# A change to a kernel

A Trainium2 kernel in raw Bass. Each change is traced through the code before it is run; then its result is given, and at the end why.

## The inputs

From the reference program:

~~~python
D_MODEL = 1024
BATCH = 1
SEQ = 512
DEPTH = 2
GRID_W = 64
CTX_LEN = 256
N_HEADS_TOTAL = 16
HEAD_DIM = D_MODEL // N_HEADS_TOTAL
N_HEADS_A = 4
N_KV_A = 2
N_HEADS_B = 4
DIFF_DIM = HEAD_DIM // 2
N_HEADS_C = 4
N_KV_C = 2
N_HEADS_D = 4
MIX_WIDTH = (N_HEADS_A + N_HEADS_B + N_HEADS_C + N_HEADS_D) * HEAD_DIM
Q_BLOCK = 128
WINDOW = 128
NA_ROWS = 8
NA_COLS = 16
ROPE_BASE = 10000.0
N_EXPERTS = 16
D_EXPERT = 1024
CAPACITY_FACTOR = 2
EPS = 1e-6
NEG_INF = -1e30
PROJ_WIDTHS = (
    N_HEADS_A * HEAD_DIM, N_KV_A * HEAD_DIM, N_KV_A * HEAD_DIM,
    N_HEADS_B * HEAD_DIM, N_HEADS_B * HEAD_DIM, N_HEADS_B * HEAD_DIM,
    N_HEADS_C * HEAD_DIM, N_KV_C * HEAD_DIM, N_KV_C * HEAD_DIM,
    N_HEADS_D * HEAD_DIM, N_HEADS_D * HEAD_DIM, N_HEADS_D * HEAD_DIM,
)
PROJ_DIM = sum(PROJ_WIDTHS)
SPLIT_POINTS = tuple(int(s) for s in np.cumsum(PROJ_WIDTHS)[:-1])
kernel_name = 'hybrid_dit_parallel_heads_ec_moe'
_drawn_inputs = setup_inputs
def setup_inputs(seed: int = 0) -> dict:
    key = jax.random.key(seed)
    ks = jax.random.split(key, 26)
    f32 = jnp.float32
    nrm = lambda k, shape, s: jax.random.normal(k, shape, f32) * s
    return {
        'x': nrm(ks[0], (BATCH, SEQ, D_MODEL), 1.0),
        'c': nrm(ks[1], (BATCH, D_MODEL), 1.0),
        'ctx': nrm(ks[2], (BATCH, CTX_LEN, D_MODEL), 1.0),
        'c_ctx': nrm(ks[3], (D_MODEL,), 1.0),
        'w_ada': nrm(ks[4], (DEPTH, D_MODEL, 6 * D_MODEL), 0.5 * D_MODEL ** -0.5),
        'b_ada': nrm(ks[5], (DEPTH, 6 * D_MODEL), 0.02),
        'g_pre_mix': 1.0 + nrm(ks[6], (DEPTH, D_MODEL), 0.05),
        'g_post_mix': 1.0 + nrm(ks[7], (DEPTH, D_MODEL), 0.05),
        'g_pre_ffn': 1.0 + nrm(ks[8], (DEPTH, D_MODEL), 0.05),
        'g_post_ffn': 1.0 + nrm(ks[9], (DEPTH, D_MODEL), 0.05),
        'w_in': nrm(ks[10], (DEPTH, D_MODEL, PROJ_DIM), D_MODEL ** -0.5),
        'w_out': nrm(ks[11], (DEPTH, MIX_WIDTH, D_MODEL), MIX_WIDTH ** -0.5),
        'q_gain_a': 1.0 + nrm(ks[12], (DEPTH, HEAD_DIM), 0.05),
        'k_gain_a': 1.0 + nrm(ks[13], (DEPTH, HEAD_DIM), 0.05),
        'lam_q1': nrm(ks[14], (DEPTH, DIFF_DIM), 0.1),
        'lam_k1': nrm(ks[15], (DEPTH, DIFF_DIM), 0.1),
        'lam_q2': nrm(ks[16], (DEPTH, DIFF_DIM), 0.1),
        'lam_k2': nrm(ks[17], (DEPTH, DIFF_DIM), 0.1),
        'subln_gain_b': 1.0 + nrm(ks[18], (DEPTH, HEAD_DIM), 0.05),
        'sink_c': nrm(ks[19], (DEPTH, N_HEADS_C), 0.5),
        'rpb_d': nrm(ks[20], (DEPTH, N_HEADS_D, 2 * NA_ROWS - 1, 2 * NA_COLS - 1), 0.5),
        'w_router': nrm(ks[21], (DEPTH, D_MODEL, N_EXPERTS), D_MODEL ** -0.5),
        'w_gate': nrm(ks[22], (DEPTH, N_EXPERTS, D_MODEL, D_EXPERT), D_MODEL ** -0.5),
        'w_up': nrm(ks[23], (DEPTH, N_EXPERTS, D_MODEL, D_EXPERT), D_MODEL ** -0.5),
        'w_down': nrm(ks[24], (DEPTH, N_EXPERTS, D_EXPERT, D_MODEL), D_EXPERT ** -0.5),
    }
def setup_inputs(seed=0):
    import zlib
    import numpy as np
    out = dict(_drawn_inputs(seed))
    spreads = {}
    factors = {'q_gain_a': 4.196, 'k_gain_a': 5.514, 'sink_c': 8.0}
    for name, (base, spread) in spreads.items():
        noise = np.random.default_rng([zlib.crc32(name.encode()), seed]).standard_normal(out[name].shape)
        drawn = base * np.exp(spread * noise) if base else spread * noise
        out[name] = jnp.asarray(drawn.astype(out[name].dtype))
    for name, factor in factors.items():
        out[name] = (out[name] * factor).astype(out[name].dtype)
    return out
~~~

## The kernel

This version passes the check below. Parts that the changes do not touch are left out, as marked.

~~~python
from contextlib import ExitStack
import math
import numpy as np
# ... lines 4 to 9 stand in the diff
AX_X = mybir.AxisListType.X
P = 128
D = 1024
KC = D // P
SEQ, CTX = 512, 256
NT, NC = (SEQ + CTX) // P, CTX // P
DEPTH = 2
HD = 64
GRID_W = 64
PROJ = 2560
NE = 16
# ... lines 21 to 23 left out
SCALE = HD ** -0.5
SCALE_B = (HD // 2) ** -0.5
# ... lines 26 to 36 stand in the diff
    return 0.8 - 0.6 * math.exp(-0.3 * l)
def rope_table():
    t = np.arange(SEQ)
    parts = []
    for dim in (HD, HD // 2):
        n = dim // 4
        inv = (np.float32(10000.0) ** (-np.arange(n, dtype=np.float32) / np.float32(n))).astype(np.float32)
        rows = (t // GRID_W).astype(np.float32)
        cols = (t % GRID_W).astype(np.float32)
        ang = np.concatenate([rows[:, None] * inv, cols[:, None] * inv], axis=-1).astype(np.float32)
        cos, sin = np.cos(ang), np.sin(ang)
# ... lines 48 to 108 stand in the diff
        for t in range(NT):
            for g in range(5):
                reads = not (g == 2 and l == DEPTH - 1 and t < NC)
# ... lines 112 to 122 left out
RAW_READ, P_LAST, SINKS = _counts()
# ... lines 124 to 127 left out
def hybrid_dit(nc, I, out, xn_dram, y_dram, rp_dram):
    with ExitStack() as ctx:
        def sb(name, shape, dt=F32):
            return ctx.enter_context(nc.sbuf_tensor(name, shape, dt))
        def sem(name):
            return ctx.enter_context(nc.semaphore(name))
        X = sb("X", [P, NT, D])
        ident = sb("ident", [P, P])
# ... lines 136 to 152 left out
        nlam = sb("nlam", [P, DEPTH])
        halfneg = sb("halfneg", [P, 8])
# ... lines 155 to 163 stand in the diff
                                **{x: s for x, s in zip(names[1:], shape[1:])})
            return v
        ada_ring = [at(80 + 16 * s, [KC, 512]) for s in range(3)]
        ada_row = [at(128 + 2 * s, [512], parts=2) for s in range(4)]
# ... lines 168 to 184 stand in the diff
        OT = [at(140 + 4 * s, [KC, P]) for s in range(2)]
        junk = at(148, [D])
        upd = at(152, [D])
# ... lines 188 to 193 stand in the diff
        hs = at(142, [D], parts=96)
        hsT = at(146, [KC, 96])
        sg = at(149, [2, 512], parts=96)
# ... lines 197 to 216 left out
        def pb(b, n=1):
            return ps[:, b:b + n, :].rearrange("p b n -> p (b n)")
# ... lines 219 to 236 left out
        s_prj = sem("s_prj")
        s_raw = sem("s_raw")
# ... lines 239 to 247 stand in the diff
        s_rpl = sem("s_rpl")
        s_bias = sem("s_bias")
        s_wout = sem("s_wout")
        s_sc = sem("s_sc")
        s_mx = sem("s_mx")
        s_ex = sem("s_ex")
# ... lines 254 to 289 left out
        s_w = [sem(f"s_w{s}") for s in range(RING)]
# ... lines 291 to 303 left out
        s_z = sem("s_z")
# ... lines 305 to 310 left out
        s_vlam = sem("s_vlam")
        s_ach = sem("s_ach")
# ... lines 313 to 318 stand in the diff
            return 0 if l < DEPTH - 1 else NC
        N_CLEAR = sum(NT - first_tile(l) for l in range(DEPTH))
        @block.sync
        def _(sp):
            def small(dst, src):
                sp.dma_start(dst, src).then_inc(s_in, 16)
# ... lines 325 to 329 left out
            def ada_load(n):
                if n >= 4:
                    sp.wait_ge(s_adat, n - 3)
# ... lines 333 to 361 left out
            for l in range(DEPTH):
                for t in range(NT - first_tile(l)):
                    sp.dma_start(y_dram[l][P * t:P * t + P, :], zero).then_inc(s_z, 16)
            for l in range(DEPTH):
                rows = LAYER_ROWS[l]
                if l == 0:
                    sp.wait_ge(s_z, 16 * N_CLEAR)
                sp.wait_ge(s_rpz, l + 1)
                sp.dma_start(rp[:, 48:79], I["rpb_d"][l].rearrange("h r c -> (h r) c")).then_inc(s_rpi, 16)
                sp.wait_ge(s_rpi, 16 * (l + 1))
                sp.dma_start(rp_dram[l].rearrange("c (r j) -> r c j", j=P),
                             rp.unsqueeze(1).broadcast_to([60, GRID_W, P])).then_inc(s_rpw, 16)
                sp.wait_ge(s_rpw, 16 * (l + 1))
                sp.wait_ge(s_prj, 5 * NT * (l + 1))
                for up in range(2):
                    for h in range(4):
# ... lines 378 to 384 stand in the diff
                wd = I["w_down"][l].rearrange("e (c p) n -> e p c n", p=P)
                def load_unit(e, part, slot):
                    if part < 4:
                        src = (wg, wu)[part % 2][e, :, :, 512 * (part // 2):512 * (part // 2) + 512]
                        dst = unit[slot].rearrange("p (c n) -> p c n", n=512)
                    else:
                        src = wd[e, :, 4 * (part - 4):4 * (part - 4) + 4, :]
# ... lines 392 to 409 stand in the diff
                        sp.dma_start(win[:, :, 512 * g:512 * g + 512],
                                     I["w_in"][l + 1].rearrange("(c p) n -> p c n", p=P)[:, :, 512 * g:512 * g + 512]
                                     ).then_inc(s_win[g], 16)
                sp.wait_ge(s_sct, 16 * NE * (l + 1))
                for n in rows:
                    t = ROW_TILES[n][1] - first_tile(l)
                    if n >= 2:
                        sp.wait_ge(s_yu, n - 1)
                    sp.dma_start(yrow[n % 2], y_dram[l][P * t:P * t + P, :]).then_inc(s_yl[n % 2], 16)
            for j, n in enumerate(LAYER_ROWS[DEPTH - 1]):
                sp.wait_ge(s_yu, n + 1)
                sp.dma_start(out[0, P * j:P * j + P, :], X[:, NC + j, :]).then_inc(s_out, 16)
            sp.wait_ge(s_out, 16 * (NT - NC))
        @block.gpsimd
        def _(pool):
            chain = [0]
            def link(ins):
                chain[0] += 1
                ins.then_inc(s_pch, 1)
                pool.wait_ge(s_pch, chain[0])
# ... lines 430 to 449 left out
            def inverse_root(dst, src, width, n_el, wait, done, value):
                pool.wait_ge(wait, value)
                link(pool.tensor_scalar(dst, src, 1.0 / width, EPS, ALU.mult, ALU.add))
                pool.tensor_tensor(dst, dst, halfneg[:, 0:n_el], ALU.pow).then_inc(done, 1)
            for l in range(DEPTH):
# ... lines 455 to 459 left out
                for t in range(NT):
                    n = NT * l + t
                    inverse_root(st[:, 8:14], st[:, 2:8], HD, 6, s_hss, s_hrs, n + 1)
# ... lines 463 to 468 stand in the diff
                        pool.wait_ge(s_on, n + 1)
                        inverse_root(st[:, 20:24], st[:, 16:20], HD, 4, s_bss, s_brs, n + 2)
# ... lines 471 to 477 left out
                M = 96 if l < DEPTH - 1 else CAP_X
# ... lines 479 to 508 left out
        def _(pe):
# ... lines 510 to 538 left out
            def gate_rows():
# ... lines 540 to 544 left out
                mm.then_inc(s_gm, 1)
                gate_no[0] += 1
            for l in range(DEPTH):
                def turn_rows(n):
                    pe.wait_ge(s_xn, n + 1)
                    if n:
                        pe.wait_ge(s_ht, n)
# ... lines 552 to 565 stand in the diff
                for t in range(NT):
                    n = NT * l + t
                    pe.wait_ge(s_ht, n + 1)
                    for g in range(5):
                        G = 5 * n + g
                        lo, hi = KV_SPAN[g] if only_kv(t) else (0, 512)
                        if t == 0:
                            pe.wait_ge(s_win[g], 16 * (l + 1))
                        if G >= 2:
                            pe.wait_ge(s_raw, G - 1)
                        for c in range(KC):
# ... lines 577 to 608 stand in the diff
                        src = Pb[(k - 1) % 4] if v["mixer"] == "B" else Pb[k % 4]
                        for j in range(v["nk"] // P):
                            mm = pe.transpose(pb(4 + j // 4)[:, P * (j % 4):P * (j % 4) + P], src[:, P * j:P * j + P], ident[:])
                        mm.then_inc(s_tn, 1)
                    for v in step["pv"]:
                        m = v["m"]
                        pe.wait_ge(s_ta, m + 1)
                        pe.wait_ge(s_tb, v["wide"])
                        if m >= 2:
# ... lines 618 to 624 stand in the diff
                for _ in range(2):
                    gate_rows()
                    pe.wait_ge(s_gb, gate_no[0])
                def turn_out(n):
                    t = ROW_TILES[n][1]
                    pe.wait_ge(s_on, n + 1)
                    if n:
                        pe.wait_ge(s_oc, n)
# ... lines 633 to 639 stand in the diff
                        turn_out(n + 1)
                    pe.wait_ge(s_oc, n + 1)
                    if n >= 2:
# ... lines 643 to 649 stand in the diff
                    pe.wait_ge(s_fxn, n + 1)
                    if n >= 2:
                        pe.wait_ge(s_fh, n - 1)
                        pe.wait_ge(s_fv, n - 1)
                    for c in range(KC):
                        mm = pe.transpose(pb(2 * (n % 2) + c // 4)[:, P * (c % 4):P * (c % 4) + P],
                                          fxn[n % 2][:, P * c:P * c + P], ident[:])
                    mm.then_inc(s_ft, 1)
                def turn_aff(n):
# ... lines 659 to 661 left out
                    pe.transpose(pb(6 + n % 2)[0:NE, 0:P], lg[:, n % 2, :], ident[:]).then_inc(s_lt, 1)
# ... lines 663 to 679 left out
                M = 96 if l < DEPTH - 1 else CAP_X
                pe.wait_ge(s_top, l + 1)
                pe.transpose(pb(4)[0:M, 0:NE], vals[:, 0:M], ident[0:NE, 0:NE])
                pe.transpose(pb(5)[0:M, 0:NE], idxf[:, 0:M], ident[0:NE, 0:NE]).then_inc(s_tt, 1)
                pe.wait_ge(s_tc, 2 * (l + 1))
                def turn_xe(e):
                    E = NE * l + e
                    pe.wait_ge(s_g[e % 2], 16 * (E // 2 + 1))
                    for half in range(2):
# ... lines 689 to 691 left out
                        for c in range(4 * half, 4 * half + 4):
                            mm = pe.transpose(pb(6 + half)[:, P * (c % 4):P * (c % 4) + M], xe[e % 2][0:M, P * c:P * c + P],
                                              ident[0:M, 0:M])
# ... lines 695 to 702 stand in the diff
                    if E:
                        pe.wait_ge(s_hs, 2 * (E - 1) + half + 1)
                    for c in range(KC):
                        mm = pe.matmul(pb(2 * half + part)[0:M, :], xeT[e % 2][:, c, 0:M], w[:, c, :],
                                       start=(c == 0), stop=(c == KC - 1))
                    mm.then_inc(s_wf, 1)
# ... lines 709 to 746 left out
        def _(act):
# ... lines 748 to 758 left out
            for l in range(DEPTH):
# ... lines 760 to 779 left out
                for t in range(NT):
                    n = NT * l + t
                    only_kv = l == DEPTH - 1 and t < NC
                    for g in range(5):
                        G = 5 * n + g
                        act.wait_ge(s_prj, G + 1)
                        if RAW_READ[G - 2] if G >= 2 else 0:
                            act.wait_ge(s_rawf, RAW_READ[G - 2])
                        for what, col, width, dst in GROUPS[g]:
                            if only_kv and what[0] == "q":
                                continue
                            src = pb(2 + G % 2)[:, col:col + width]
                            if what == "v":
                                ins = act.activation(V[:, t, dst:dst + width], src, ACT.Copy)
                            else:
                                ins = act.activation(raw[G % 2][:, col:col + width], src, ACT.Copy)
                        ins.then_inc(s_raw, 1)
                        if g == 1 and t + 1 < NT:
# ... lines 798 to 812 stand in the diff
                            act.activation(skx[:, k % 8:k % 8 + 1], sink8[:, l, u["h"]:u["h"] + 1], ACT.Exp,
                                           bias=nmx[:, k % 8:k % 8 + 1], scale=SCALE).then_inc(s_sk, 1)
                    for v in step["turn"]:
# ... lines 816 to 820 left out
                        act.activation(PT[m % 2][:, 0:w], pb(4)[:, 0:w], ACT.Copy).then_inc(s_ta, 1)
# ... lines 822 to 859 left out
                M = 96 if l < DEPTH - 1 else CAP_X
# ... lines 861 to 901 left out
        def _(dve):
            chain = [0]
            def link(ins):
                chain[0] += 1
                ins.then_inc(s_vch, 1)
                dve.wait_ge(s_vch, chain[0])
# ... lines 908 to 929 left out
            ins.then_inc(s_mod, 1)
# ... lines 931 to 936 left out
            dve.tensor_reduce(lams[:].rearrange("p l j -> p (l j)"), lamp[:].rearrange("p l j d -> p (l j) d"), AX_X,
                              ALU.add).then_inc(s_vlam, 1)
            dve.wait_ge(s_ach, 2)
            for l in range(DEPTH):
# ... lines 941 to 947 stand in the diff
                if q:
                    dve.wait_ge(s_gm, q)
                for c in range(KC):
                    ins = dve.tensor_scalar(diag[:, c, :], ident[:], gate[:, l, s, k, c:c + 1], None, ALU.mult)
                ins.then_inc(s_gd, 1)
                gate_no[0] += 1
            for l in range(DEPTH):
                rows = LAYER_ROWS[l]
                def normalise(n):
                    t = n - NT * l
                    dve.wait_ge(s_rs, n + 1)
# ... lines 959 to 1013 stand in the diff
                        if not work:
                            continue
                        dve.wait_ge(s_raw, G + 1)
                        r = raw[G % 2]
                        if g == 0:
                            lo = 256 if only_kv else 0
                            heads = slice(lo // HD, 6)
# ... lines 1021 to 1026 left out
                            dve.tensor_reduce(st[:, 2 + heads.start:8], n3, AX_X, ALU.add).then_inc(s_hss, 1)
# ... lines 1028 to 1030 left out
                            for j, (a, b) in enumerate(((0, 256), (256, 384))):
                                if a >= lo:
                                    v3 = tmp[0][:, a:b].rearrange("p (h d) -> p h d", d=HD)
                                    link(dve.tensor_tensor(v3, v3, qkgain[:, l, j, :].unsqueeze(1).broadcast_to(
# ... lines 1035 to 1060 stand in the diff
                            if u["right"]:
                                e = u["nk"]
                                link(dve.tensor_tensor(S[:, e - P:e], S[:, e - P:e], bandR[:], ALU.add))
# ... lines 1064 to 1068 left out
                        link(dve.tensor_reduce(nm, S[:, 0:u["nk"]], AX_X, ALU.max, negate=True))
                        if u["mixer"] == "C":
                            dve.tensor_scalar(nm, nm, nsink8[:, l, u["h"]:u["h"] + 1], SCALE, ALU.min, ALU.mult).then_inc(s_mx, 1)
# ... lines 1072 to 1081 stand in the diff
                        link(dve.tensor_tensor(rx[:, b:b + 1], rx[:, b:b + 1], nlam[:, l:l + 1], ALU.mult))
                        p0, p1 = Pb[(k - 1) % 4][:, 0:prev["nk"]], Pb[k % 4][:, 0:prev["nk"]]
                        link(dve.tensor_scalar(p1, p1, rx[:, b:b + 1], None, ALU.mult))
                        dve.scalar_tensor_tensor(p0, p0, rx[:, a:a + 1], p1, ALU.mult, ALU.add).then_inc(s_cb, 1)
                    for v in step["turn"]:
                        if v["nk"] > 512:
# ... lines 1088 to 1091 left out
                            dve.tensor_copy(PT[m % 2][:, 512:v["nk"]], pb(5)[:, 0:v["nk"] - 512]).then_inc(s_tb, 1)
# ... lines 1093 to 1184 left out
                M = 96 if l < DEPTH - 1 else CAP_X
# ... lines 1186 to 1228 left out
        return nc.dram_tensor(name, shape, F32, kind="Internal").ap()
# ... lines 1230 to 1235 left out
~~~

## The check

Each version is built for the chip and then run in the instruction-level simulator with its race detector on. The run must end, and the outputs must be finite and agree with the reference within bounds. A version can fail by a data race, a semaphore race, a deadlock, NaN or inf, wrong values, a read of memory that it has not written, or a refusal by the build. The simulator fills memory that was never written with NaN and refuses most reads of bytes that still belong to an earlier tile.

## Change 1, to the kernel above

~~~diff
--- before.py
+++ after.py
@@ -4,6 +4,7 @@
 import concourse.bass as bass
 from concourse import mybir
 F32 = mybir.dt.float32
+F32R = mybir.dt.float32r
 U32 = mybir.dt.uint32
 ALU = mybir.AluOpType
 ACT = mybir.ActivationFunctionType
@@ -26,11 +27,11 @@
 INV_SCALE = 1.0 / SCALE
 KiB = 256
 GROUPS = [
-    [("qa", 0, 256, 0), ("ka", 256, 128, 1024), ("v", 384, 128, 0)],
-    [("qb", 0, 256, 256), ("kb", 256, 256, 1152)],
+    [("qa", 0, 256, 0), ("ka", 256, 128, 0), ("v", 384, 128, 0)],
+    [("qb", 0, 256, 256), ("kb", 256, 256, 128)],
     [("v", 0, 256, 128), ("qc", 256, 256, 512)],
-    [("kc", 0, 128, 1408), ("v", 128, 128, 384), ("qd", 256, 256, 768)],
-    [("kd", 0, 256, 1536), ("v", 256, 256, 512)],
+    [("kc", 0, 128, 384), ("v", 128, 128, 384), ("qd", 256, 256, 768)],
+    [("kd", 0, 256, 512), ("v", 256, 256, 512)],
 ]
 KV_SPAN = [(256, 512), (256, 512), (0, 256), (0, 256), (0, 512)]
 def lam_init(l):
@@ -48,61 +49,71 @@
         parts += [np.repeat(cos, 2, axis=1), np.stack([-sin, sin], axis=-1).reshape(SEQ, dim)]
     return np.concatenate(parts, axis=1).astype(np.float32)
 def attention_plan():
-    scores, values = [], []
+    entries, scores, values, steps = [], [], [], []
+    turned = 0
+    def turn(l, t, x):
+        nonlocal turned
+        entries.append(dict(turn=True, l=l, t=t, mixer="ABCD"[x], x=x, no=turned, slot=len(entries),
+                            before=len(scores)))
+        turned += 1
+        part.append(entries[-1])
     for l in range(DEPTH):
-        for t in range(0 if l < DEPTH - 1 else NC, NT):
+        part = []
+        tiles = range(0 if l < DEPTH - 1 else NC, NT)
+        order = [(t, x) for t in tiles for x in range(4)]
+        turn(l, *order[0])
+        for at, (t, x) in enumerate(order):
             i = t - NC
-            for mixer in "ABCD":
-                for h in range(4):
-                    for c in range(2 if mixer == "B" else 1):
-                        u = dict(l=l, t=t, i=i, mixer=mixer, h=h, c=c, k=len(scores))
-                        if i < 0:
-                            u["segs"], u["vt"] = [(0, 0, 256)], [0, 1]
-                        elif mixer == "C":
-                            first, n = max(i - 1, 0), 3 if 0 < i < NT - NC - 1 else 2
-                            u["segs"] = [(0, 0, 256), (256, CTX + P * first, 256)]
-                            if n == 3:
-                                u["segs"].append((512, CTX + P * (first + 2), P))
-                            u["vt"] = [0, 1] + [NC + first + j for j in range(n)]
-                            u["left"] = i > 0
-                            u["right"] = i < NT - NC - 1
-                        else:
-                            u["segs"], u["vt"] = [(0, 0, 512), (512, 512, 256)], list(range(NT))
-                        u["nk"] = len(u["vt"]) * P
-                        if mixer in "AC":
-                            u["half"], u["qp"] = h // 2, (0 if mixer == "A" else 4) + h % 2
-                            u["kp"] = 0 if mixer == "A" else 3
-                            u["vcol"] = (0 if mixer == "A" else 384) + HD * (h // 2)
-                        else:
-                            u["half"], u["qp"] = h % 2, (2 if mixer == "B" else 6) + h // 2
-                            u["kp"] = (1 if mixer == "B" else 4) + h // 2
-                            u["vcol"] = (128 if mixer == "B" else 512) + HD * h
-                        u["ocol"] = 256 * "ABCD".index(mixer) + HD * h
-                        scores.append(u)
-                        if mixer != "B" or c == 1:
-                            u["m"] = len(values)
-                            values.append(u)
+            mixer = "ABCD"[x]
+            for h in range(4):
+                for c in range(2 if mixer == "B" else 1):
+                    u = dict(turn=False, l=l, t=t, i=i, mixer=mixer, h=h, c=c, k=len(scores), slot=len(entries),
+                             q=turned - 1)
+                    if i < 0:
+                        u["segs"], u["vt"] = [(0, 0, 256)], [0, 1]
+                    elif mixer == "C":
+                        first, n = max(i - 1, 0), 3 if 0 < i < NT - NC - 1 else 2
+                        u["segs"] = [(0, 0, 256), (256, CTX + P * first, 256)]
+                        if n == 3:
+                            u["segs"].append((512, CTX + P * (first + 2), P))
+                        u["vt"] = [0, 1] + [NC + first + j for j in range(n)]
+                        u["left"] = i > 0
+                        u["right"] = i < NT - NC - 1
+                    else:
+                        u["segs"], u["vt"] = [(0, 0, 512), (512, 512, 256)], list(range(NT))
+                    u["nk"] = len(u["vt"]) * P
+                    u["kv"] = (0, 2, 6, 8)[x] + (h // 2 if mixer in "AC" else h)
+                    u["ocol"] = 256 * x + HD * h
+                    scores.append(u)
+                    entries.append(u)
+                    part.append(u)
+                    if mixer != "B" or c == 1:
+                        u["m"] = len(values)
+                        values.append(u)
+                    if (h, c) == (1, 0) and at + 1 < len(order):
+                        turn(l, *order[at + 1])
+        steps.append(part)
     wide = diffs = 0
     for v in values:
         wide += v["nk"] > 512
         v["wide"] = wide
         diffs += v["mixer"] == "B"
         v["diffs"] = diffs
-    steps = []
-    for l in range(DEPTH):
-        mine = [u for u in scores if u["l"] == l]
-        part = [dict(score=u, turn=[], pv=[]) for u in mine] + [dict(score=None, turn=[], pv=[]) for _ in range(4)]
+    out = []
+    for l, part in enumerate(steps):
+        rows = [dict(entry=u, turn=[], pv=[]) for u in part] + [dict(entry=None, turn=[], pv=[]) for _ in range(4)]
+        base = part[0]["slot"]
         for v in values:
             if v["l"] == l:
                 lag = 3 if v["mixer"] == "B" else 2
-                part[v["k"] - mine[0]["k"] + lag]["turn"].append(v)
-                part[v["k"] - mine[0]["k"] + lag + 1]["pv"].append(v)
-        steps.append(part)
-    return scores, values, steps
-SCORES, VALUES, STEPS = attention_plan()
-for _part in STEPS:
-    for _no, _step in enumerate(_part):
-        _step["no"] = _no
+                rows[v["slot"] - base + lag]["turn"].append(v)
+                rows[v["slot"] - base + lag + 1]["pv"].append(v)
+        for no, row in enumerate(rows):
+            row["no"] = no
+        out.append(rows)
+    return entries, scores, values, out
+ENTRIES, SCORES, VALUES, STEPS = attention_plan()
+TURNS = [e for e in ENTRIES if e["turn"]]
 def _counts():
     raw_read, done = [], 0
     for l in range(DEPTH):
@@ -155,9 +166,13 @@
         st = sb("st", [P, 64])
         wr = sb("wr", [P, KC, NE])
         arena = sb("arena", [P, 170 * KiB])
-        def at(kib, shape, dt=None, parts=P):
+        base = nc.lookup_mloc(arena).addr
+        def at(kib, shape, parts=P, rounded=None):
             n = int(np.prod(shape))
-            v = arena[0:parts, int(kib * KiB):int(kib * KiB) + n]
+            if rounded:
+                v = nc.alloc_sbuf_tensor_at(rounded, [P, n], F32R, offset=base + int(kib * 1024))[0:parts, 0:n]
+            else:
+                v = arena[0:parts, int(kib * KiB):int(kib * KiB) + n]
             if len(shape) > 1:
                 names = "abcd"[:len(shape)]
                 v = v.rearrange(f"p ({' '.join(names)}) -> p {' '.join(names)}",
@@ -168,17 +183,20 @@
         crow, crow2 = at(0, [D], parts=2), at(4, [D], parts=2)
         grow = at(8, [D], parts=8)
         win = at(0, [KC, PROJ])
-        qT = at(80, [8, NT * P])
-        kT = at(104, [6, NT * P])
+        Qrows = at(80, [NT, D])
+        Krows = at(104, [NT, 768])
         V = at(122, [NT, 768])
         xn = at(140, [D])
         hT = [at(144 + 4 * s, [KC, P]) for s in range(2)]
         raw = [at(152 + 2 * s, [512]) for s in range(2)]
         tmp = [at(156 + 2 * s, [512]) for s in range(3)]
-        qk = at(162, [1792])
         rpbT = at(0, [4, 14, GRID_W])
-        wout = at(16, [KC, D])
-        Ost = at(48, [NT, D])
+        Kst = at(14, [12, NT * P], rounded="Kst")
+        Qst = [at(50 + 4 * s, [2, 4, P], rounded=f"Qst{s}") for s in range(2)]
+        Qd, Qd_r = ([at(58 + 4 * s, [2, 512], rounded=r and f"Qd{s}") for s in range(2)] for r in (False, True))
+        Kd, Kd_r = ([at(66 + 6 * s, [12, P], rounded=r and f"Kd{s}") for s in range(2)] for r in (False, True))
+        wout = [at(x, [D]) for x in (104, 108, 112, 116, 66, 70, 74, 0)]
+        Ost = Qrows
         Pb = [at(140 + 3 * s, [768]) for s in range(4)]
         PT = [at(152 + 3 * s, [768]) for s in range(2)]
         rp = at(169.5, [P], parts=60)
@@ -188,6 +206,7 @@
         diag = at(156, [KC, P])
         GB = at(160, [2, D])
         RING = 8
+        SLOT = (1, 2, 3, 0, 4, 5, 6, 7)
         unit = [at(16 * s, [4096]) for s in range(RING)]
         xe = [at(128 + 4 * s, [D], parts=96) for s in range(2)]
         xeT = [at(136 + 3 * s, [KC, 96]) for s in range(2)]
@@ -239,9 +258,11 @@
         s_rawf = sem("s_rawf")
         s_hss = sem("s_hss")
         s_hrs = sem("s_hrs")
-        s_qk = sem("s_qk")
-        s_qkt = sem("s_qkt")
-        s_qkc = sem("s_qkc")
+        s_kd = sem("s_kd")
+        s_kt = sem("s_kt")
+        s_kc = sem("s_kc")
+        s_qh = sem("s_qh")
+        s_ql = sem("s_ql")
         s_rpi = sem("s_rpi")
         s_rpz = sem("s_rpz")
         s_rpw = sem("s_rpw")
@@ -313,6 +334,11 @@
         s_pch = sem("s_pch")
         block = ctx.enter_context(nc.Block())
         n_small = [0]
+        def paired(q, mixer):
+            d = HD // 2 if mixer == "B" else HD
+            q = q.rearrange("p (h d) -> p h d", d=d)
+            return (q.unsqueeze(2).broadcast_to([P, 256 // d, 2, d]),
+                    lambda v: v.rearrange("p (h r d) -> p h r d", r=2, d=d))
         def kind(t):
             return 0 if t < NC else 1
         def first_tile(l):
@@ -378,7 +404,9 @@
                         src = bass.AP(rp_dram.tensor, l * GRID_W * 60 * P + 63 + P * (15 * h + 1 - up),
                                       [[60 * P - 1, GRID_W], [P, 14], [1, GRID_W]])
                         sp.dma_start(rpbT[64 * up:64 * up + 64, h], src).then_inc(s_rpl, 16)
-                sp.dma_start(wout, I["w_out"][l].rearrange("(c p) n -> p c n", p=P)).then_inc(s_wout, 16)
+                sp.wait_ge(s_kc, NT * (l + 1))
+                for c in range(7):
+                    sp.dma_start(wout[c], I["w_out"][l][P * c:P * c + P, :]).then_inc(s_wout, 16)
                 sp.dma_start(wr[:], I["w_router"][l].rearrange("(c p) n -> p c n", p=P)).then_inc(s_wr, 16)
                 wg = I["w_gate"][l].rearrange("e (c p) f -> e p c f", p=P)
                 wu = I["w_up"][l].rearrange("e (c p) f -> e p c f", p=P)
@@ -392,18 +420,19 @@
                         dst = unit[slot].rearrange("p (c n) -> p c n", n=D)
                     sp.dma_start(dst, src).then_inc(s_w[slot], 16)
                 sp.wait_ge(s_pv, LAYER_VALUES[l][-1] + 1)
-                for n in range(4):
-                    load_unit(0, n, (n + 5) % RING)
+                sp.dma_start(wout[7], I["w_out"][l][7 * P:D, :]).then_inc(s_wout, 16)
+                for n in range(3):
+                    load_unit(0, n, SLOT[n % RING])
                 sp.wait_ge(s_om, rows[-1] + 1)
-                for n in range(4, 8):
-                    load_unit(n // 6, n % 6, (n + 5) % RING)
+                for n in range(3, 8):
+                    load_unit(n // 6, n % 6, SLOT[n % RING])
                 for n in rows:
                     t = ROW_TILES[n][1] - first_tile(l)
                     sp.wait_ge(s_fxn, n + 1)
                     sp.dma_start(xn_dram[l][P * t:P * t + P, :], fxn[n % 2]).then_inc(s_fst[n % 2], 16)
                 for n in range(8, 96):
                     sp.wait_ge(s_wf, 96 * l + n - 7)
-                    load_unit(n // 6, n % 6, (n + 5) % RING)
+                    load_unit(n // 6, n % 6, SLOT[n % RING])
                 if l + 1 < DEPTH:
                     sp.wait_ge(s_wf, 96 * (l + 1))
                     for g in range(5):
@@ -463,6 +492,13 @@
                     if t + 1 < NT:
                         pool.wait_ge(s_xn, n + 1)
                         inverse_root(st[:, 1:2], st[:, 0:1], D, 1, s_ss, s_rs, n + 2)
+                for e in TURNS:
+                    if e["l"] != l:
+                        continue
+                    pool.wait_ge(s_qh, e["no"] + 1)
+                    q, dup = paired(Qrows[:, e["t"], 256 * e["x"]:256 * e["x"] + 256], e["mixer"])
+                    pool.tensor_tensor(dup(Qd_r[e["no"] % 2][:, 1]), q, dup(Qd[e["no"] % 2][:, 0]), ALU.subtract
+                                       ).then_inc(s_ql, 1)
                 inverse_root(st[:, 20:24], st[:, 16:20], HD, 4, s_bss, s_brs, rows[0] + 1)
                 for n in rows:
                     if n < rows[-1]:
@@ -552,14 +588,6 @@
                     for c in range(KC):
                         mm = pe.transpose(pb(c // 4)[:, P * (c % 4):P * (c % 4) + P], xn[:, P * c:P * c + P], ident[:])
                     mm.then_inc(s_xt, 1)
-                def turn_qk(n, only_kv):
-                    pe.wait_ge(s_qk, n + 1)
-                    if n:
-                        pe.wait_ge(s_qkc, n)
-                    for b in range(8 if only_kv else 0, 14):
-                        o = b if b < 8 else b
-                        mm = pe.transpose(pb(4 + o // 4)[:, P * (o % 4):P * (o % 4) + P], qk[:, P * b:P * b + P], ident[:])
-                    mm.then_inc(s_qkt, 1)
                 def only_kv(t):
                     return l == DEPTH - 1 and t < NC
                 turn_rows(NT * l)
@@ -577,32 +605,43 @@
                             mm = pe.matmul(pb(2 + G % 2)[:, lo:hi], hT[n % 2][:, c, :],
                                            win[:, c, 512 * g + lo:512 * g + hi], start=(c == 0), stop=(c == KC - 1))
                         mm.then_inc(s_prj, 1)
-                        if g == 0 and t:
-                            turn_qk(n - 1, only_kv(t - 1))
                         if g == 2 and t + 1 < NT:
                             turn_rows(n + 1)
-                turn_qk(NT * l + NT - 1, False)
-                pe.wait_ge(s_qkc, NT * (l + 1))
-                pe.wait_ge(s_raw, 5 * NT * (l + 1))
+                for t in range(NT):
+                    n = NT * l + t
+                    pe.wait_ge(s_kd, n + 1)
+                    if n >= 2:
+                        pe.wait_ge(s_kc, n - 1)
+                    for b in range(12):
+                        mm = pe.transpose(pb(4 * (n % 2) + b // 4)[:, P * (b % 4):P * (b % 4) + P], Kd[n % 2][:, b, :], ident[:])
+                    mm.then_inc(s_kt, 1)
+                pe.wait_ge(s_kc, NT * (l + 1))
                 for step in STEPS[l]:
-                    u = step["score"]
+                    u = step["entry"]
                     if u:
-                        k = u["k"]
-                        if k >= 2:
-                            pe.wait_ge(s_ex, k - 1)
-                        r0 = HD * u["half"] + (32 * u["c"] if u["mixer"] == "B" else 0)
-                        r1 = r0 + (32 if u["mixer"] == "B" else HD)
+                        S = pb(2 * (u["slot"] % 2), 2)
+                        if u["slot"] >= 2:
+                            pe.wait_ge(s_ex, u["slot"] - 1)
+                    if u and u["turn"]:
+                        pe.wait_ge(s_ql, u["no"] + 1)
+                        for b in range(8):
+                            mm = pe.transpose(S[:, P * b:P * b + P], Qd[u["no"] % 2][:, b // 4, P * (b % 4):P * (b % 4) + P],
+                                              ident[:])
+                        mm.then_inc(s_sc, 1)
+                    elif u:
+                        r0, r1 = (HD * u["c"], HD * u["c"] + HD) if u["mixer"] == "B" else (0, P)
+                        pe.wait_ge(s_ex, TURNS[u["q"]]["slot"] + 1)
                         for col, src, width in u["segs"]:
-                            mm = pe.matmul(pb(2 * (k % 2), 2)[:, col:col + width],
-                                           qT[r0:r1, u["qp"], P * u["t"]:P * u["t"] + P],
-                                           kT[r0:r1, u["kp"], src:src + width], start=True, stop=True)
+                            for part in range(2):
+                                mm = pe.matmul(S[:, col:col + width], Qst[u["q"] % 2][r0:r1, part, u["h"], :],
+                                               Kst[r0:r1, u["kv"], src:src + width], start=(part == 0), stop=(part == 1))
                         mm.then_inc(s_sc, 1)
                     for v in step["turn"]:
                         m, k = v["m"], v["k"]
                         if v["mixer"] == "B":
                             pe.wait_ge(s_cb, v["diffs"])
                         else:
-                            pe.wait_ge(s_ex, k + 1)
+                            pe.wait_ge(s_ex, v["slot"] + 1)
                         if m:
                             pe.wait_ge(s_ta, m)
                             pe.wait_ge(s_tb, v["wide"] - (v["nk"] > 512))
@@ -618,7 +657,7 @@
                             pe.wait_ge(s_o, m - 1)
                         for j, vt in enumerate(v["vt"]):
                             mm = pe.matmul(pb(6 + m % 2)[:, 0:HD], PT[m % 2][:, P * j:P * j + P],
-                                           V[:, vt, v["vcol"]:v["vcol"] + HD], start=(j == 0), stop=(j == len(v["vt"]) - 1))
+                                           V[:, vt, HD * v["kv"]:HD * v["kv"] + HD], start=(j == 0), stop=(j == len(v["vt"]) - 1))
                         mm.then_inc(s_pv, 1)
                 rows = LAYER_ROWS[l]
                 pe.wait_ge(s_o, LAYER_VALUES[l][-1] + 1)
@@ -633,7 +672,7 @@
                     for c in range(KC):
                         mm = pe.transpose(pb(c // 4)[:, P * (c % 4):P * (c % 4) + P], Ost[:, t, P * c:P * c + P], ident[:])
                     mm.then_inc(s_ot, 1)
-                pe.wait_ge(s_wout, 16 * (l + 1))
+                pe.wait_ge(s_wout, 16 * KC * (l + 1))
                 turn_out(rows[0])
                 for n in rows:
                     if n < rows[-1]:
@@ -643,7 +682,7 @@
                         pe.wait_ge(s_xu, n - 1)
                     for h in range(2):
                         for c in range(KC):
-                            mm = pe.matmul(pb(2 + 2 * (n % 2) + h), OT[n % 2][:, c, :], wout[:, c, 512 * h:512 * h + 512],
+                            mm = pe.matmul(pb(2 + 2 * (n % 2) + h), OT[n % 2][:, c, :], wout[c][:, 512 * h:512 * h + 512],
                                            start=(c == 0), stop=(c == KC - 1))
                     mm.then_inc(s_om, 1)
                 def turn_f(n):
@@ -695,8 +734,8 @@
                         mm.then_inc(s_et, 1)
                 def weights(e, part):
                     n = 6 * e + part
-                    pe.wait_ge(s_w[(n + 5) % RING], 16 * (12 * l + n // RING + 1))
-                    return unit[(n + 5) % RING]
+                    pe.wait_ge(s_w[SLOT[n % RING]], 16 * (12 * l + n // RING + 1))
+                    return unit[SLOT[n % RING]]
                 def gate_up(e, half, part):
                     w = weights(e, 2 * half + part).rearrange("p (c n) -> p c n", n=512)
                     E = NE * l + e
@@ -798,15 +837,36 @@
                             square_rows(n + 1)
                         if g == 2 and t + 1 < NT:
                             modulate(n + 1)
+                def high_parts(no):
+                    e = TURNS[no]
+                    q, dup = paired(Qrows[:, e["t"], 256 * e["x"]:256 * e["x"] + 256], e["mixer"])
+                    if no >= 2:
+                        act.wait_ge(s_sc, TURNS[no - 2]["slot"] + 1)
+                    act.activation(dup(Qd_r[no % 2][:, 0]), q, ACT.Copy).then_inc(s_qh, 1)
+                first = [e["no"] for e in TURNS if e["l"] == l]
+                act.wait_ge(s_rawf, RAW_READ[5 * NT * (l + 1) - 1])
+                high_parts(first[0])
+                high_parts(first[1])
+                for t in range(NT):
+                    n = NT * l + t
+                    act.wait_ge(s_kt, n + 1)
+                    act.activation(Kst[:, :, P * t:P * t + P], pb(4 * (n % 2), 3).rearrange("p (b n) -> p b n", n=P),
+                                   ACT.Copy).then_inc(s_kc, 1)
                 for step in STEPS[l]:
-                    u = step["score"]
-                    if u:
+                    u = step["entry"]
+                    if u and u["turn"]:
+                        act.wait_ge(s_sc, u["slot"] + 1)
+                        act.activation(Qst[u["no"] % 2].rearrange("p s h n -> p (s h n)"), pb(2 * (u["slot"] % 2), 2),
+                                       ACT.Copy).then_inc(s_ex, 1)
+                        if u["no"] + 2 <= first[-1]:
+                            high_parts(u["no"] + 2)
+                    elif u:
                         k = u["k"]
                         act.wait_ge(s_mx, k + 1)
                         last = P_LAST[k]
                         if last:
                             act.wait_ge(s_tn, last)
-                        act.activation(Pb[k % 4][:, 0:u["nk"]], pb(2 * (k % 2), 2)[:, 0:u["nk"]], ACT.Exp,
+                        act.activation(Pb[k % 4][:, 0:u["nk"]], pb(2 * (u["slot"] % 2), 2)[:, 0:u["nk"]], ACT.Exp,
                                        bias=nmx[:, k % 8:k % 8 + 1], scale=SCALE_B if u["mixer"] == "B" else SCALE,
                                        accum_out=sumx[:, k % 8:k % 8 + 1]).then_inc(s_ex, 1)
                         if u["mixer"] == "C":
@@ -941,7 +1001,6 @@
                 link(dve.tensor_tensor(nlam[:, l:l + 1], lams[:, l, 1:2], lams[:, l, 0:1], ALU.subtract))
                 link(dve.tensor_scalar(nlam[:, l:l + 1], nlam[:, l:l + 1], lam_init(l), None, ALU.subtract))
             dve.wait_ge(s_const, 2)
-            dve.wait_ge(s_z, 16 * N_CLEAR)
             gate_no = [0]
             def gate_rows(l, s, k):
                 q = gate_no[0]
@@ -959,55 +1018,33 @@
                     if n:
                         dve.wait_ge(s_xt, n)
                     dve.tensor_scalar(xn, X[:, t, :], st[:, 1:2], None, ALU.mult).then_inc(s_xn, 1)
-                def rotate(dst, src, t, heads, dim):
-                    if t < NC:
-                        link(dve.tensor_copy(dst, src))
-                        return
+                def rotate(src, t, heads, dim):
                     off = 0 if dim == HD else 128
                     table = rope[:, t - NC, off:off + 2 * dim]
                     cos = table[:, 0:dim].unsqueeze(1).broadcast_to([P, heads, dim])
                     sin = table[:, dim:2 * dim].rearrange("p (j e) -> p e j", e=2)
-                    w = heads * dim
-                    a = tmp[1][:, 0:w].rearrange("p (h d) -> p h d", d=dim)
-                    b = tmp[2][:, 0:w].rearrange("p (h d) -> p h d", d=dim)
-                    s3 = src if len(src.shape) == 3 else src.rearrange("p (h d) -> p h d", d=dim)
+                    a = tmp[1][:, 0:heads * dim].rearrange("p (h d) -> p h d", d=dim)
+                    b = tmp[2][:, 0:heads * dim].rearrange("p (h j e) -> p e h j", e=2, j=dim // 2)
+                    s3 = src.rearrange("p (h d) -> p h d", d=dim)
+                    s4 = src.rearrange("p (h j e) -> p e h j", e=2, j=dim // 2)
                     dve.tensor_tensor(a, s3, cos, ALU.mult)
                     for e in range(2):
-                        o = b.rearrange("p h (j e) -> p e h j", e=2)[:, e]
-                        i = s3.rearrange("p h (j e) -> p e h j", e=2)[:, 1 - e]
-                        ins = dve.tensor_tensor(o, i, sin[:, e].unsqueeze(1).broadcast_to([P, heads, dim // 2]), ALU.mult)
+                        ins = dve.tensor_tensor(b[:, e], s4[:, 1 - e],
+                                                sin[:, e].unsqueeze(1).broadcast_to([P, heads, dim // 2]), ALU.mult)
                     link(ins)
-                    return a, b
-                def place(what, col, width, dst, n, t, src):
+                def place(what, width, dst, t, src):
                     dim = HD // 2 if what[1] == "b" else HD
-                    out = qk[:, dst:dst + width]
-                    swap = what in ("qa", "qc")
-                    def order(v):
-                        return v.rearrange("p (a b d) -> p a b d", a=2, b=2)
-                    if swap:
-                        out = out.rearrange("p (b a d) -> p a b d", b=2, a=2)
+                    out = (Qrows if what[0] == "q" else Krows)[:, t, dst:dst + width]
                     if what[1] == "d" or t < NC:
-                        return dve.tensor_copy(out, order(src) if swap else src)
-                    rotate(None, src, t, width // dim, dim)
-                    a, b = tmp[1][:, 0:width], tmp[2][:, 0:width]
-                    if swap:
-                        a, b = order(a), order(b)
-                    return dve.tensor_tensor(out, a, b, ALU.add)
-                def store_qk(n, only_kv):
-                    t = n - NT * l
-                    dve.wait_ge(s_qkt, n + 1)
-                    if not only_kv:
-                        dve.tensor_copy(qT[:, :, P * t:P * t + P], pb(4, 2).rearrange("p (b n) -> p b n", n=P))
-                    dve.tensor_copy(kT[:, :, P * t:P * t + P], pb(6, 2)[:, 0:768].rearrange("p (b n) -> p b n", n=P)
-                                    ).then_inc(s_qkc, 1)
+                        return dve.tensor_copy(out, src)
+                    rotate(src, t, width // dim, dim)
+                    return dve.tensor_tensor(out, tmp[1][:, 0:width], tmp[2][:, 0:width], ALU.add)
                 normalise(NT * l)
                 for t in range(NT):
                     n = NT * l + t
                     only_kv = l == DEPTH - 1 and t < NC
                     for g in range(5):
                         G = 5 * n + g
-                        if g == 0 and t:
-                            store_qk(n - 1, l == DEPTH - 1 and t - 1 < NC)
                         if g == 2 and t + 1 < NT:
                             normalise(n + 1)
                         work = [x for x in GROUPS[g] if x[0] != "v" and not (only_kv and x[0][0] == "q")]
@@ -1035,26 +1072,37 @@
                                         [P, (b - a) // HD, HD]), ALU.mult))
                             r = tmp[0]
                         for j, (what, col, width, dst) in enumerate(work):
-                            ins = place(what, col, width, dst, n, t, r[:, col:col + width])
+                            ins = place(what, width, dst, t, r[:, col:col + width])
                             if j < len(work) - 1:
                                 link(ins)
-                        if g < 4:
-                            ins.then_inc(s_rawf, 1)
-                            dve.wait_ge(s_rawf, RAW_READ[G])
-                        else:
+                        ins.then_inc(s_rawf, 1)
+                        dve.wait_ge(s_rawf, RAW_READ[G])
+                for t in range(NT):
+                    n = NT * l + t
+                    if n >= 2:
+                        dve.wait_ge(s_kt, n - 1)
+                    spans = [(b0, b1, d) for b0, b1, d in ((0, 2, HD), (2, 6, HD // 2), (6, 12, HD))]
+                    for part in range(2):
+                        for b0, b1, d in spans:
+                            src = Krows[:, t, HD * b0:HD * b1].rearrange("p (h d) -> p h d", d=d)
+                            hi, lo = (v[n % 2][:, b0:b1, :].rearrange("p b n -> p (b n)")
+                                      .rearrange("p (h s d) -> p s h d", s=2, d=d) for v in (Kd, Kd_r))
+                            if part == 0:
+                                ins = dve.tensor_copy(lo[:, 0], src)
+                            else:
+                                ins = dve.tensor_tensor(lo[:, 1], src, hi[:, 0], ALU.subtract)
+                        if part == 0:
                             link(ins)
-                            dve.tensor_copy(st[:, 40:41], st[:, 8:9]).then_inc(s_rawf, 1)
-                            dve.tensor_copy(st[:, 41:42], st[:, 8:9]).then_inc(s_qk, 1)
-                store_qk(NT * l + NT - 1, False)
+                    ins.then_inc(s_kd, 1)
                 dve.wait_ge(s_rpl, 16 * 8 * (l + 1))
                 bias = rpbT.rearrange("p h s c -> p (h s) c")
                 mask = colmask[:].unsqueeze(1).broadcast_to([P, 56, GRID_W])
                 link(dve.scalar_tensor_tensor(bias, bias, INV_SCALE, mask, ALU.mult, ALU.add))
                 for step in STEPS[l]:
-                    u = step["score"]
-                    if u:
-                        k, S = u["k"], pb(2 * (u["k"] % 2), 2)
-                        dve.wait_ge(s_sc, k + 1)
+                    u = step["entry"]
+                    if u and not u["turn"]:
+                        k, S = u["k"], pb(2 * (u["slot"] % 2), 2)
+                        dve.wait_ge(s_sc, u["slot"] + 1)
                         if u["mixer"] == "C" and u["i"] >= 0:
                             if u["left"]:
                                 link(dve.tensor_tensor(S[:, 256:384], S[:, 256:384], bandL[:], ALU.add))
@@ -1072,10 +1120,10 @@
                         else:
                             dve.tensor_scalar(nm, nm, SCALE_B if u["mixer"] == "B" else SCALE, None, ALU.mult).then_inc(s_mx, 1)
                     j = step["no"]
-                    prev = STEPS[l][j - 1]["score"] if j else None
-                    if prev and prev["mixer"] == "B" and prev["c"] == 1:
+                    prev = STEPS[l][j - 1]["entry"] if j else None
+                    if prev and not prev["turn"] and prev["mixer"] == "B" and prev["c"] == 1:
                         k = prev["k"]
-                        dve.wait_ge(s_ex, k + 1)
+                        dve.wait_ge(s_ex, prev["slot"] + 1)
                         a, b = (k - 1) % 8, k % 8
                         dve.reciprocal(rx[:, a:a + 1], sumx[:, a:a + 1])
                         link(dve.reciprocal(rx[:, b:b + 1], sumx[:, b:b + 1]))
~~~

### Trace

1. The hunks in order:
   - F32R name.
   - `GROUPS` destinations for K, now columns of `Krows`.
   - `attention_plan`: turn entries, `slot`, `q`, `kv`, lag by slot.
   - `at(..., rounded=)`: F32R tensors placed over the arena.
   - Layout: `Qrows` 80-104, `Krows` 104-122, `Kst` 14-50, `Qst` 50-58, `Qd` 58-66, `Kd` 66-78, `wout` in eight pieces, `Ost = Qrows`.
   - `SLOT`; semaphores `s_kd`, `s_kt`, `s_kc`, `s_qh`, `s_ql`; helper `paired`.
   - Sync loads of `wout` and units.
   - Pool low parts of Q.
   - PE: `turn_qk` and the waits on `s_qkc` and `s_raw` go; K transposes, Q transposes and two-part scores come in.
   - ACT: `high_parts`, copies to `Kst` and `Qst`.
   - DVE: the `s_z` wait goes, `place` is simpler, `Kd` is split, steps go by slot.

2. K layout. `Krows` holds A at 0-128, B at 128-384, C at 384-512, D at 512-768. Spans (0,2), (2,6), (6,12) times 64 cover it. For width 64, block b is 64 high columns, then 64 low. For B, 4 blocks hold 8 groups of high 32, low 32, so map c starts at row 64c, as `(HD * u["c"], HD * u["c"] + HD)` reads. `kv` starts 0, 2, 6, 8 match, and `V` columns 64*kv give 0, 128, 384, 512. The names `hi, lo` are the F32 and F32R views: part 0 writes through F32R, `link(ins)` follows, part 1 subtracts `hi[:, 0]`. Correct.

3. Are the bytes behind F32R operands written first? `Kst` is 12*768*4 = 36 KiB, written by ACT for all six tiles before PE passes `pe.wait_ge(s_kc, NT * (l + 1))`. `Qst` is written whole (1024 columns) at a turn. Both score operands are F32R and the PSUM output is F32. `Kd` and `Qd` name the same bytes as their `_r` forms because `base` is the arena's address. Pool touches only SBUF here.

4. Does removing the PE wait on `s_raw` expose bank 2? At n=0 the K transposes use banks 0-2, and G=28 was in bank 2. PE waits `s_kd` 1; DVE reaches that after `dve.wait_ge(s_raw, G + 1)` with G=29, so `s_raw` is 30. Banks 0-1 were drained before `s_ht` 6. At n=2, `s_kc` 1 covers tile 0. The first score slots use banks 0-3 after `s_kc` 6. Closed.

5. Overlap with `win` (0-80). DVE writes `Kd`, and ACT writes `Qd` and `Kst`, only after the last projection: DVE by the wait above, ACT by `s_prj` 30. In layer 1 the same holds with 60.

6. `wout`. The pieces at 104-120 replace `Krows` and those at 66-78 replace `Kd`; `s_kc` 6 implies every `s_kt` and every `s_kd`. The piece at 0-4 replaces `rpbT` after the last `s_pv`. Eight DMAs give 128, and PE waits for 16*8. Units in slots 1, 2, 3 cover 16-64, where `Kst`, `Qst` and `Qd` are dead after the last `s_pv`. Slots 0, 4, 5, 6, 7 follow `s_om`. `SLOT` is a permutation, so each slot still gets 12 loads per layer.

7. `Ost = Qrows`. Output (t, x) overwrites the columns of Q (t, x). ACT reads them before `s_qh`, pool before `s_ql`, PE transposes after `s_ql`, and scores and PV come later. No unread Q is overwritten.

8. Counters. `s_rawf` gets one increment per group with work, g=4 included, as before. `s_sc` and `s_ex` now get one per entry, turn or score, and every wait uses slot+1 of the entry it waits for. PE at slot 2 waits `s_ex` 1. `high_parts(no + 2)` waits for the `s_sc` value ACT has just passed. `Pb` reuse: a B pair turns at slot+3, and score k+3 comes at that slot or later; PE issues that turn without needing its exp. No cycle appears. The location of `zero` is on an omitted line, so the removed `s_z` wait is not judged on it; sync still waits `s_z` before the bias loads.

9. Is `Qst[u["q"] % 2]` the unit's own Q? The field is `q=turned - 1`, evaluated as each score is created. By hand in layer 0:
   - Before the loop, `turn(l, *order[0])`: no=0, slot 0, `turned`=1.
   - (t=0, A): h=0 gets slot 1, q=0. h=1 gets slot 2, q=0. Then `if (h, c) == (1, 0)` calls `turn` for (0, B): no=1, slot 3, `turned`=2.
   - h=2 gets slot 4, q=2-1=1. h=3 gets slot 5, q=1.

   Turn no=1 carries mixer B's queries. Heads 2 and 3 of A therefore take `Qst[1]`.

10. Could `Qst[1]` somehow hold A's queries? Turn 1 has `x`=1, ACT's `high_parts(1)` reads `Qrows[:, 0, 256:512]`, PE transposes `Qd[1]`, and ACT copies it to `Qst[1]`. PE's slot 4 waits `s_ex` for `TURNS[1]["slot"] + 1` = 4, met after that copy. Head 2 of A is thus scored with B's third 128-column block, against A's K. Nothing corrects it afterwards.

11. Middle and last trips. (0, B): h=0 c=0, h=0 c=1 and h=1 c=0 get q=1; then turn 2 is made, and h=1 c=1 with both maps of h=2 and h=3 get q=2, mixer C's queries. At the layer's last unit (5, D), `at + 1` equals the length, no turn is added, and all four heads get q=23, correct. Every other unit has late heads with the next unit's queries.

12. Does this also race? Turn 2 overwrites `Qst[0]` after `s_sc` reaches its slot+1. The Trainium skill states that matmuls complete in program order, so all earlier readers of `Qst[0]` are finished. Later readers with q=2 wait for that copy. The access is ordered, written and finite; the softmax subtracts its own maximum, so no NaN arises.

13. Weighing: buffers, banks and counts close on the printed lines. The certain fault on any schedule is that `q=turned - 1` moves to the next block after the mid-unit turn. About half the heads attend with another mixer's queries, which alters attention outputs far beyond rounding. The run should end with finite but wrong values.

Verdict before the run: it gives wrong values (chance of passing: 4 in 100).

### Result

The version read memory that it had not written, or went out of bounds.

~~~text
RuntimeError: Attempt to read data for sbuf tensor arena (id: 29) accessed memory that's potentially conflicting with
  - Kd0_54 (line 173, 
~~~

## Trying a fix

The message refuses a read of `arena` (id 29) because its bytes may conflict with `Kd0_54`, the tensor `at` places at its line 173; the rest is cut. DVE's split writes `lo[:, 0]` through `Kd_r`, then reads the same bytes as `hi[:, 0]` through `Kd`, an arena slice. Equal addresses do not make them one tensor: after the rounded write the bytes belong to `Kd0`. The change's paired `Kd` and `Kd_r` definitions set this off. Pool's read of `Qd` repeats it. A repair must keep the rounding writes and read the owner's bytes as F32; deriving both F32 lists from the rounded tensors mends every reader. Separately, steps 9 to 11 hold: `q` must be fixed before the mid-unit turn.

~~~diff
--- before.py
+++ after.py
@@ -66,8 +66,9 @@
             i = t - NC
             mixer = "ABCD"[x]
+            own = turned - 1
             for h in range(4):
                 for c in range(2 if mixer == "B" else 1):
                     u = dict(turn=False, l=l, t=t, i=i, mixer=mixer, h=h, c=c, k=len(scores), slot=len(entries),
-                             q=turned - 1)
+                             q=own)
                     if i < 0:
                         u["segs"], u["vt"] = [(0, 0, 256)], [0, 1]
@@ -194,6 +195,7 @@
         Kst = at(14, [12, NT * P], rounded="Kst")
         Qst = [at(50 + 4 * s, [2, 4, P], rounded=f"Qst{s}") for s in range(2)]
-        Qd, Qd_r = ([at(58 + 4 * s, [2, 512], rounded=r and f"Qd{s}") for s in range(2)] for r in (False, True))
-        Kd, Kd_r = ([at(66 + 6 * s, [12, P], rounded=r and f"Kd{s}") for s in range(2)] for r in (False, True))
+        Qd_r = [at(58 + 4 * s, [2, 512], rounded=f"Qd{s}") for s in range(2)]
+        Kd_r = [at(66 + 6 * s, [12, P], rounded=f"Kd{s}") for s in range(2)]
+        Qd, Kd = ([v.bitcast(F32) for v in views] for views in (Qd_r, Kd_r))
         wout = [at(x, [D]) for x in (104, 108, 112, 116, 66, 70, 74, 0)]
         Ost = Qrows
~~~

Every reader of `Kd` and `Qd` now names the tensor that wrote the bytes, while the transposes still see F32. `own` gives all heads of a unit its own turn; the next turn fills the other `Qst`, so no live buffer is overwritten. No increment and no buffer's address changes. The risks are whether the view accepts `bitcast` after `rearrange`, whether the build accepts the F32 view of a rounded tensor, and the removed `s_z` wait, whose buffer is not printed. Chance of passing: 66 in 100.

The patched version passed the check.

The patched version passed, and was not run on a chip. Reading `Kd` and `Qd` as F32 views of their rounded tensors only quiets the check: the same bytes are read at the same addresses, with no added wait and no part of the change given up. `q=own` is the one edit that changes what the kernel computes. The reads of `Qd` and the `q=own` repair had no run of their own. The pass also shows that the build accepts `bitcast` after `rearrange` here, and that removing the `s_z` wait does not fail the check.

## Why change 1 failed

The rule comes from the check's text: most reads of bytes that still belong to an earlier tile are refused. The message applies it to two tensors, `arena` and `Kd0`; that the last writer holds the bytes is inferred, and the pass agrees with it. Before the change `at` placed no tensor over the arena: each view that it gave was a slice of `arena`, so for those views reader and writer always agreed.

By the code, this aliasing would harm no chip: `offset=base + int(kib * 1024)` gives equal addresses, and `link(ins)` orders the read after the write.

On a chip. Only the checker objects to this; by the code and the pages no harm to the result on a chip follows (not run).

The trace in hindsight. Step 3 went wrong. It asked who wrote the bytes, then closed `Kd` and `Qd` with "name the same bytes as their `_r` forms because `base` is the arena's address". Equal addresses were assumed to be enough, though the check also follows which tensor owns them. Step 2 had both names in hand and ended "Correct". The `if rounded:` branch beside `v = arena[...]`, and the pair `for r in (False, True)`, show two tensors before any run.

Steps 9 to 11 describe a real fault in the code: `q=turned - 1` changes inside a block. The patched version does not have it, since `own = turned - 1` is taken before the head loop and used as `q=own`. Its wrong values were never seen in a run, because the refused read comes before any score. Step 13 ranked it first only because step 3 had closed.

To carry over. When a change lays a second tensor over an arena, for instance to give bytes another dtype, check that each read goes through the tensor that last wrote them, for instance by a bitcast of it; an equal address does not satisfy this check.
